# A change to a kernel

A Trainium2 kernel in raw Bass. Each change is traced through the code before it is run; then its result is given, and at the end why.

## The inputs

From the reference program:

~~~python
D_MODEL = 1024
BATCH = 1
SEQ = 2048
DEPTH = 1
DEC_BATCH = 8
DEC_SEQ = 4
PAST_LEN = 16384
PAGE_SIZE = 128
D_MIX = D_MODEL
CONV_CH = D_MIX // 2
CONV_WIDTH = 31
CONV_GROUPS = 4
MLSTM_HEADS = 4
MLSTM_WIDTH = D_MIX - CONV_CH
MLSTM_HEAD_DIM = MLSTM_WIDTH // MLSTM_HEADS
MLSTM_CHUNK = 64
D_FF = ((8 * D_MODEL // 3 + 127) // 128) * 128
FFN_CONV_WIDTH = 3
PLE_DIM = 256
EPS = 1e-6
OFF_Q = 2 * CONV_CH
OFF_K = OFF_Q + MLSTM_WIDTH
OFF_V = OFF_K + MLSTM_WIDTH
OFF_O = OFF_V + MLSTM_WIDTH
OFF_I = OFF_O + MLSTM_WIDTH
OFF_F = OFF_I + MLSTM_HEADS
IN_COLS = OFF_F + MLSTM_HEADS
kernel_name = "hymba_conformer_mlstm_convffn_step"
_drawn_inputs = setup_inputs
def setup_inputs(seed: int = 0) -> dict:
    key = jax.random.key(seed)
    ks = jax.random.split(key, 32)
    nrm = jax.random.normal
    f32 = jnp.float32
    def gain(kk, n):
        return 1.0 + 0.05 * nrm(kk, (DEPTH, n), f32)
    return {
        "x_prompt": nrm(ks[0], (BATCH, SEQ, D_MODEL), f32),
        "x_sample": nrm(ks[1], (DEC_BATCH, DEC_SEQ, D_MODEL), f32),
        "p_prompt": nrm(ks[2], (DEPTH, BATCH, SEQ, PLE_DIM), f32),
        "p_sample": nrm(ks[3], (DEPTH, DEC_BATCH, DEC_SEQ, PLE_DIM), f32),
        "state_conv_mix": 0.5 * nrm(ks[4], (DEPTH, DEC_BATCH, CONV_WIDTH - 1, CONV_CH), f32),
        "state_mlstm_C": 0.3 * nrm(ks[5], (DEPTH, DEC_BATCH, MLSTM_HEADS, MLSTM_HEAD_DIM, MLSTM_HEAD_DIM), f32),
        "state_mlstm_n": 0.5 * jnp.abs(nrm(ks[6], (DEPTH, DEC_BATCH, MLSTM_HEADS, MLSTM_HEAD_DIM), f32)),
        "state_mlstm_m": nrm(ks[7], (DEPTH, DEC_BATCH, MLSTM_HEADS), f32),
        "state_conv_ffn": nrm(ks[8], (DEPTH, DEC_BATCH, FFN_CONV_WIDTH - 1, 2 * D_FF), f32),
        "g_mix_pre": gain(ks[9], D_MODEL),
        "w_in": nrm(ks[10], (DEPTH, D_MODEL, IN_COLS), f32) * D_MODEL ** -0.5,
        "b_igate": 0.1 * nrm(ks[11], (DEPTH, MLSTM_HEADS), f32),
        "b_fgate": 3.0 + 0.5 * nrm(ks[12], (DEPTH, MLSTM_HEADS), f32),
        "w_conv_mix": nrm(ks[13], (DEPTH, CONV_WIDTH, CONV_CH), f32) * CONV_WIDTH ** -0.5,
        "b_conv_mix": 0.02 * nrm(ks[14], (DEPTH, CONV_CH), f32),
        "g_conv_norm": gain(ks[15], CONV_CH),
        "b_conv_norm": 0.02 * nrm(ks[16], (DEPTH, CONV_CH), f32),
        "g_mlstm_norm": gain(ks[17], MLSTM_WIDTH),
        "w_out": nrm(ks[18], (DEPTH, D_MIX, D_MODEL), f32) * D_MIX ** -0.5,
        "g_mix_post": gain(ks[19], D_MODEL),
        "g_ffn_pre": gain(ks[20], D_MODEL),
        "w_up": nrm(ks[21], (DEPTH, D_MODEL, 2 * D_FF), f32) * D_MODEL ** -0.5,
        "w_conv_ffn": nrm(ks[22], (DEPTH, FFN_CONV_WIDTH, 2 * D_FF), f32) * FFN_CONV_WIDTH ** -0.5,
        "b_conv_ffn": 0.02 * nrm(ks[23], (DEPTH, 2 * D_FF), f32),
        "w_down": nrm(ks[24], (DEPTH, D_FF, D_MODEL), f32) * D_FF ** -0.5,
        "g_ffn_post": gain(ks[25], D_MODEL),
        "g_ple": gain(ks[26], D_MODEL),
        "w_ple": nrm(ks[27], (DEPTH, PLE_DIM, D_MODEL), f32) * PLE_DIM ** -0.5,
        "w_ple_gate": nrm(ks[28], (DEPTH, D_MODEL, D_MODEL), f32) * D_MODEL ** -0.5,
    }
def setup_inputs(seed=0):
    import zlib
    import numpy as np
    out = dict(_drawn_inputs(seed))
    spreads = {}
    factors = {'b_conv_mix': 2.679, 'b_conv_norm': 4.698, 'b_conv_ffn': 3.649, 'g_ple': 23.189}
    for name, (base, spread) in spreads.items():
        noise = np.random.default_rng([zlib.crc32(name.encode()), seed]).standard_normal(out[name].shape)
        drawn = base * np.exp(spread * noise) if base else spread * noise
        out[name] = jnp.asarray(drawn.astype(out[name].dtype))
    for name, factor in factors.items():
        out[name] = (out[name] * factor).astype(out[name].dtype)
    return out
~~~

## The kernel

This version passes the check below. Parts that the changes do not touch are left out, as marked.

~~~python
from contextlib import ExitStack
import numpy as np
import concourse.bass as bass
from concourse import mybir
ALU = mybir.AluOpType
ACT = mybir.ActivationFunctionType
F32 = mybir.dt.float32
F32R = mybir.dt.float32r
BF16 = mybir.dt.bfloat16
P = 128
D = 1024
KD = D // P
# ... lines 13 to 16 left out
T = TOK // NBLK
# ... lines 18 to 22 left out
CW = 31
CT = 4
H = 4
DF = 2816
FT = DF // P
FH = FT // 2
# ... lines 29 to 31 left out
GROUPS = 108
UNITS = 108
# ... lines 34 to 39 left out
RING = 3
# ... lines 41 to 43 left out
        self.g_upa = G_EARLY + (0 if last else EARLY)
# ... lines 45 to 48 left out
        self.g_fin = self.g_next + (0 if last else LATE)
# ... lines 50 to 53 left out
        self.u_fin = self.u_next + (0 if last else LATE)
AT = {last: Places(last) for last in (False, True)}
# ... lines 56 to 60 left out
    at = AT[last]
# ... lines 62 to 86 left out
        elif g not in (AT[last].g_dna + 1, AT[last].g_dnb + 1):
# ... lines 88 to 109 left out
def source_of(u, last, mid=False):
    if u < FRONT:
        return W_EARLY + u
    if mid and G_OUT <= u < G_EARLY + TAIL:
        return W_EARLY + u - G_OUT if u < G_OUT + TAIL else u - FRONT - TAIL
    if u < G_EARLY:
        return u - FRONT
    if last:
        return u - FRONT if u < AT[True].u_fin else fin_row(u - AT[True].u_fin)
    if u < G_EARLY + EARLY:
        return W_EARLY + u - G_EARLY
    if u < AT[False].u_next:
        return u - FRONT - EARLY
    return W_LATE + u - AT[False].u_next if u < AT[False].u_fin else fin_row(u - AT[False].u_fin)
# ... lines 124 to 166 left out
class Signal:
    def __init__(self, sem, per, ring=0, unit=1):
        self.sem, self.per, self.ring, self.unit = sem, per, ring, unit
    def done(self, blk, k):
        return blk * (self.per * self.unit) + (self.ring + k) * self.unit
    def free(self, blk, j):
        return blk * (self.per * self.unit) + (j + 1) * self.unit
def hymba_layer(nc, t):
    ctx = ExitStack()
    with ctx:
        def sb(name, shape, dt=F32):
            return ctx.enter_context(nc.sbuf_tensor(name, shape, dt))
        def signal(name, per, ring=0, unit=1):
            return Signal(ctx.enter_context(nc.semaphore(name)), per, ring, unit)
        with nc.sbuf_tensor("f_split", [P, FH, 2, T], F32R) as f:
            pass
        f_room = sb("f_room", [P, FH * 2 * T])
# ... lines 184 to 189 stand in the diff
        temp_room = sb("temp_room", [P, 8 * T])
        mix_room = sb("mix_room", [P, 2970])
        qkv = sb("qkv", [P, 2, 3, T])
        sig_o = sb("sig_o", [P, H, T])
# ... lines 194 to 225 left out
        ext = temp_room[:, 0:4 * 434].rearrange("p (r s t) -> p r s t", r=2, s=2)
# ... lines 227 to 232 left out
        gelu_out = mix_room[:, 0:3 * 434].rearrange("p (r t) -> p r t", r=3)
# ... lines 234 to 248 left out
        def x_next(i, mid=False):
# ... lines 250 to 269 left out
        ident_room = out_room[:, 2 * T + KD * P:2 * T + KD * P + P]
        sel_room = out_room[:, 2 * T + KD * P + P:2 * T + KD * P + P + H * P].rearrange("p (h e) -> p h e", h=H)
        w_gates = out_room[:, 2 * T:2 * T + KD * P].rearrange("p (k e) -> p k e", e=P)
        t_dec = small[0:H, 72:80]
# ... lines 274 to 280 stand in the diff
        s_states = signal("s_states", 0, unit=16)
        s_late = signal("s_late", 0, unit=16)
        s_setup = signal("s_setup", 0)
        s_ready = signal("s_ready", 0)
# ... lines 285 to 288 left out
        s_w = [signal(f"s_w{i}", UNITS // RING, unit=16) for i in range(RING)]
        s_kept = [signal(f"s_kept{i}", 0, unit=16) for i in range(RING)]
# ... lines 291 to 296 left out
        s_evac = signal("s_evac", GROUPS, ring=2)
# ... lines 298 to 344 left out
        s_dec = signal("s_dec", 0)
        s_decint = signal("s_decint", 0)
        s_cnew = signal("s_cnew", 0)
        s_cout = [signal(f"s_cout{i}", 0, unit=16) for i in range(H)]
        s_fext = signal("s_fext", FT)
        s_fconv = signal("s_fconv", FT, ring=2)
        s_fgelu = signal("s_fgelu", FT)
        s_ff = signal("s_ff", FT)
        s_fhi = signal("s_fhi", FT)
# ... lines 354 to 373 left out
        w_kept = nc.dram_tensor("w_kept", [UNITS, P, 2 * KD * P], F32, kind="Internal").ap()
# ... lines 375 to 378 left out
        def _(sp):
            homes = {"vecs": vecs[:, :], "ident": ident[:, :]}
            late_homes = {"reset": reset[:, :, :], "w_gates": out_room[:, 2 * T:2 * T + KD * P], "b_gates": b_gates, "m_dec0": m_dec0}
            sp.dma_start(x_next_a, t["x"][0, :, 0:4]).then_inc(s_xna.sem, 16)
            sp.dma_start(x_next_b, t["x"][0, :, 4:8]).then_inc(s_xnb.sem, 16)
            for name, home in homes.items():
                sp.dma_start(home, t["consts"][name]).then_inc(s_const.sem, 16)
            def split_done(r):
                u = split_at(r)
                sp.wait_ge(s_w[u % RING].sem, s_w[u % RING].done(0, u // RING + 1))
            def load_raw(r):
                for part, cols in enumerate(raw_parts):
                    if r >= RAW:
                        u = split_at(r - RAW)
                        sp.wait_ge(s_w[u % RING].sem, s_w[u % RING].done(0, u // RING + 1) - (0 if part else 8))
                    sp.dma_start(w_raw[:, r % RAW, cols], t["w_units"][source_of(split_at(r), False)][:, cols]).then_inc(
                        s_raw[r % RAW][part].sem, 16)
            def keep(r):
                split_done(r)
                u = split_at(r)
                sp.dma_start(w_kept[source_of(u, False)], w[:, u % RING, :, :].bitcast(F32).rearrange("p s e -> p (s e)")).then_inc(
                    s_kept[u % RING].sem, 16)
            def kept(u):
                sp.wait_ge(s_kept[u % RING].sem, 16 * stores_before(u))
            def used(blk, last, u):
                back = UNITS if u < FRONT else 0
                ends, parts, _ = UNIT_ENDS[last and not back]
                if u + back in parts:
                    sp.wait_ge(s_part.sem, s_part.done(blk, parts[u] + 1))
                else:
                    sp.wait_ge(s_proj.sem, s_proj.done(blk, ends[u + back][0] - back + 1))
            def load_split(blk, last, u, mid=False):
                used(blk, last, u - RING)
                sp.dma_start(w[:, u % RING, :, :].bitcast(F32).rearrange("p s e -> p (s e)"), w_kept[source_of(u, last, mid)]).then_inc(
                    s_w[u % RING].sem, 16)
            for r in range(RAW):
                load_raw(r)
            for name, home in late_homes.items():
                sp.dma_start(home, t["consts"][name]).then_inc(s_late.sem, 16)
            for at, row, n in MASK_ROWS:
                sp.dma_start(out_room[at:at + n, 0:2 * T], t["consts"]["mask"][row:row + n]).then_inc(s_late.sem, 16)
                sp.dma_start(ident_room[at:at + n, :], t["consts"]["ident"][row:row + n]).then_inc(s_late.sem, 16)
            for at in PIECES:
                sp.dma_start(sel_room[at:at + H, :, :], t["consts"]["sel"]).then_inc(s_late.sem, 16)
            def load_kept(u):
                kept(u)
                slot, stores = stores_until(source_of(u, False))
                sp.wait_ge(s_kept[slot].sem, 16 * stores)
# ... lines 427 to 429 left out
            for r in range(RAW, SPLITS):
                ready = ready_behind(r)
# ... lines 432 to 444 left out
            def load_next(blk, u):
                sp.wait_ge(s_proj.sem, s_proj.done(blk, UNIT_ENDS[False][0][UNITS + u - RING][0] + 1))
                sp.dma_start(w[:, u % RING, :, :].bitcast(F32).rearrange("p s e -> p (s e)"), w_kept[source_of(u, False, True)]).then_inc(
                    s_w[u % RING].sem, 16)
            keep(SPLITS - 2)
            for u in range(FRONT, FRONT + RING):
# ... lines 451 to 454 left out
            with sp.Fori(1, NBLK - 1) as blk:
                for u in range(FRONT + RING, FRONT + UNITS):
                    load_split(blk, False, u, mid=True)
                for u in range(FRONT, FRONT + RING):
                    load_next(blk, u)
# ... lines 460 to 467 stand in the diff
                    sp.wait_ge(s_row.sem, s_row.done(last_blk, 1))
                    final(t["m_out"], m_row[:, 1:T + 1])
                elif u == at_last.u_fin:
                    sp.wait_ge(s_fconv.sem, s_fconv.done(last_blk, FT))
                    final(t["up_p"], up_tail[:, :, :, :])
                    final(t["up_s"], up_dec[:, :, :, :, :])
            for first, end in Y_PIECES:
                sp.wait_ge(s_fin.sem, s_fin.done(last_blk, end))
                final(t["y"][last_blk, :, first:end], x[:, first:end, :])
            sp.wait_ge(s_end.sem, 16 * (6 + len(Y_PIECES)))
            sp.wait_ge(s_yout.sem, s_yout.done(last_blk - 1, 1))
            for i in range(H):
                sp.wait_ge(s_cout[i].sem, 16)
        @block.gpsimd
        def _(pool):
            def low_part(n, r):
                slot = split_at(r) % RING
                for part, cols in enumerate(raw_parts):
                    pool.wait_ge(s_hi.sem, 2 * n + part + 1)
                    nc.gpsimd.tensor_tensor(w[:, slot, 1, cols], w_raw[:, r % RAW, cols], w[:, slot, 0, cols].bitcast(F32),
                                            ALU.subtract).then_inc(s_w[slot].sem, 8)
# ... lines 489 to 492 left out
        def _(pe):
# ... lines 494 to 496 left out
            def split_product(dst, w_hi, w_lo, a_hi, a_lo, first, last):
                mm(dst, w_hi, a_hi, start=first, stop=False)
                mm(dst, w_hi, a_lo, start=False, stop=False)
                return mm(dst, w_lo, a_hi, start=False, stop=last)
# ... lines 501 to 507 stand in the diff
                        if u != seen:
                            pe.wait_ge(s_w[u % RING].sem, s_w[u % RING].done(blk, u // RING + 1))
                            seen = u
# ... lines 511 to 517 stand in the diff
                        if n == len(blocks) - 1:
                            ins.then_inc(s_proj.sem, 1)
                        elif not last and g in (2 * FRONT - 1, G_EARLY + EARLY - 1):
                            ins.then_inc(s_hread.sem, 1)
                        if then and n in then:
                            then[n]()
            def warm(bank, count):
                for _ in range(count):
                    mm(bank[:, 0:T], sel_b[:, 0, :], mask_b[:, 0, :], start=True, stop=True)
# ... lines 527 to 532 left out
            def norm_total_last(blk, n):
                for sem, at, src in ((s_squse, 8 * n + KD - 1, sq_sum), (s_sq, 8 * n + KD, sq[:, (KD - 1) % 4, :])):
                    pe.wait_ge(sem.sem, sem.done(blk, at))
                    for c in range(NCH):
                        ins = mm(m4[0:LC, c:c + 1], src[:, c * LC:(c + 1) * LC], ones[:, 0:1],
                                 start=(sem is s_squse and c == 0), stop=True, skip_group_check=True)
                ins.then_inc(s_total.sem, 1)
            def next_total(blk):
                pe.wait_ge(s_mixf.sem, s_mixf.done(blk, CT))
                norm_total(blk, 1, sums=m5)
            def norm_spread(blk, n, bank=m3):
                    pe.wait_ge(s_rstd.sem, s_rstd.done(blk, n + 1))
                    for c in range(NCH):
                        ins = nc.tensor.transpose(bank[:, c * LC:(c + 1) * LC], rstd[0:LC, c:c + 1].to_broadcast((LC, P)),
                                                  ident[0:LC, 0:LC])
                    ins.then_inc(s_rb.sem, 1)
            def gates(then=None):
                    for k in range(KD):
                        ins = split_product(m0[0:GATES, 0:T], wg[:, 0, k, :], wg[:, 1, k, :], h[:, k, 0, :], h[:, k, 1, :],
                                            k == 0, k == KD - 1)
                        if k == KD - 1:
# ... lines 554 to 563 stand in the diff
            norm_spread(0, 0, bank=m2)
            for _ in range(5):
                mm(m0[:, 0:T], stack[:, 0:P], stack[:, :], start=True, stop=True)
            two_groups(0, False, 0, h, lambda n: pe.wait_ge(s_h.sem, s_h.done(0, n + 1)))
            for i in range(FRONT):
                if i > 1:
                    group(0, False, i, h)
# ... lines 571 to 573 left out
            def program(blk, last, mid=False):
                L = LL if last else LC
                first = not last and not mid
                def wait_h(m):
                    return lambda n: pe.wait_ge(s_h.sem, s_h.done(blk, 8 * m + n + 1))
# ... lines 579 to 586 left out
                def conv_to_tokens(c):
                    bank = m4 if first and c < CT - 1 else m5
# ... lines 589 to 597 left out
                def mix_to_features(i):
# ... lines 599 to 601 left out
                    bank = ({5: m4, 6: m2, 7: m3} if last else {1: m2, 3: m2, 5: m2, 6: m3} if mid else {5: m2, 6: m3}).get(i, m5)
# ... lines 603 to 620 left out
                def head_a(i):
# ... lines 622 to 632 left out
                    pe.wait_ge(s_evac.sem, s_evac.done(blk, 12 + 3 * i + 3))
# ... lines 634 to 684 left out
                def decode_state(i):
                    for dst, values in ((m0, wv_dec_a[0:SAMP, 0:3, :]), (m2, wv_dec_a[0:SAMP, 3:6, :]),
                                        (m3 if i < H - 1 else m1, wv_dec_b[0:SAMP, :, :])):
                        ins = mm(dst[:, 0:values.shape[1] * E1], k_dec, values, start=True, stop=True)
                    ins.then_inc(s_dec.sem, 1)
# ... lines 690 to 695 left out
                n_next, n_mix, n_ffn, n_post, n_ple = (None, 1, 2, 3, 4) if last else (1, 2, 3, 4, 5)
                m_next, m_ffn, m_again, m_ple = (None, 1, None, 2) if last else (1, 2, 3, 4)
                hf_next = 1
                turns = TURNS_LAST if last else TURNS
                for what, i in MIX_MID if mid else MIX_FIRST if first else MIX_LAST:
                    if what == "g":
                        turn = None if first else {turns["T1"]: conv_to_tokens, turns["T2"]: mix_to_features}.get(i)
                        then = {}
# ... lines 704 to 719 left out
                    elif what == "early":
                        group(blk, last, early_at(i, mid), h, None if i else wait_h(m_next), None,
# ... lines 722 to 728 left out
                    elif what == "half":
                        group(blk, last, out_at(i, mid), f, wait_mix if i == 0 else None, (0, CT))
                    elif what == "more":
                        group(blk, last, out_at(i, mid), f, wait_mix if i == 0 else None, (CT, KD - 1))
                    elif what == "rows":
                        row_columns()
                    elif what == "rest":
                        for g in range(2):
                            group(blk, last, G_OUT + g, f, None if g else wait_mix, (i, i + 1))
# ... lines 738 to 748 left out
                def spread_of(n):
                    return lambda: norm_spread(blk, n)
                def total_of(n):
                    return lambda: norm_total(blk, n)
                if last:
                    warm(m0, 4)
                for i in range(KD):
                    then = None
                    if first and i == 3:
                        then = {1: lambda: norm_total(blk, n_next, sums=m5), 5: lambda: norm_spread(blk, n_next, bank=m2)}
# ... lines 759 to 769 stand in the diff
                        then = {0: {3: total_of(n_mix), 5: spread_of(n_mix)}, 4: {1: total_of(n_ffn), 6: spread_of(n_ffn)}}
                    for i in range(TAIL if mid else 0, EARLY):
                        group(blk, last, early_at(i, mid), h, wait_h(m_next) if i == 0 else None, None,
# ... lines 773 to 783 stand in the diff
                        pe.wait_ge(s_f.sem, s_f.done(blk, half * FH + n + 1))
                    group(blk, last, down, f, wait_f, (0, FH - 1))
                    group(blk, last, down + 1, f, None, (0, FH - 1))
                    for i in range(KD):
                        group(blk, last, down + i, f, wait_f if i == 0 else None, (FH - 1, FH) if i < 2 else None)
                if not last:
                    then = {0: {4: total_of(n_post), 6: spread_of(n_post)}}
                    for i in range(LATE):
                        group(blk, last, at.g_next + i, h, wait_h(m_again) if i == 0 else None, None, then.get(i))
                    gates(None if first else {5: total_of(n_ple)})
                pe.wait_ge(s_plo.sem, s_plo.done(blk, 1))
                for n, (kind, i) in enumerate(FIN):
                    if kind == "ple":
                        group(blk, last, at.g_fin + n, p_last if last else f[:, KD:KD + PLE])
                        if first and i == 1:
                            norm_total(blk, n_ple)
                        elif i == (3 if first else 0) and not last:
                            norm_spread(blk, n_ple)
                        elif i == 1 and last:
                            norm_total(blk, n_post)
# ... lines 804 to 813 stand in the diff
        @block.scalar
        def _(act):
            fn = nc.scalar.activation
            act.sem_inc(s_evac.sem, s_evac.ring)
            act.sem_inc(s_yout.sem, s_yout.unit)
            act.wait_ge(s_setup.sem, SETUP)
            def high_part(u):
                r = SPLIT_NTH[u]
                for part, cols in enumerate(raw_parts):
                    act.wait_ge(s_raw[r % RAW][part].sem, 16 * (r // RAW + 1))
                    if u >= RING and part == 0:
                        act.wait_ge(s_kept[u % RING].sem, 16 * stores_before(u))
                    fn(w[:, u % RING, 0, cols], w_raw[:, r % RAW, cols], ACT.Copy).then_inc(s_hi.sem, 1)
# ... lines 827 to 837 left out
            def square(blk, n, i, src):
                act.wait_ge(s_squse.sem, s_squse.free(blk, 8 * n + i))
                fn(sq[:, i % 4, :], src, ACT.Square).then_inc(s_sq.sem, 1)
# ... lines 841 to 843 left out
            def high_h(blk, nth, m, i, dst, src):
                if nth is not None:
                    act.wait_ge(s_hf.sem, s_hf.done(blk, 8 * nth + i + 1))
                fn(dst[:, i, 0, :], src, ACT.Copy).then_inc(s_hhi.sem, 1)
            def front_group(blk, nth, i, split):
                g = i if not nth else early_at(i, 0 < blk) if i < EARLY else AT[False].g_next + i - EARLY
                src, c = projected(blk, g), i // 2
                if i < EARLY:
                    if i % 2 == 0:
                        act.wait_ge(s_gluuse.sem, s_gluuse.free(blk, 4 * nth + c))
                        fn(glu_v[:, c % 2, :], src, ACT.Copy).then_inc(s_evac.sem, 1)
                    else:
                        fn(glu_s[:, c % 2, :], src, ACT.Sigmoid).then_inc(s_evac.sem, 1)
                else:
                    fn(sig_o[:, i - EARLY, :], src, ACT.Sigmoid).then_inc(s_evac.sem, 1)
                split_next(blk, split, g)
            def gate_rows(blk, nth):
# ... lines 861 to 863 left out
                fn(row_f, m0[32:32 + H, 0:T], ACT.Identity, bias=b_gates[32:32 + H, :]).then_inc(s_astep.sem, 1)
# ... lines 865 to 883 left out
            for name, home in state_homes:
                act.dma_start(home, t[name]).then_inc(s_states.sem, 16)
            act.wait_ge(s_late.sem, 16 * n_late)
            fn(wg[:, 0, :, :], w_gates[:, :, 0:GATES], ACT.Copy).then_inc(s_gate_hi.sem, 1)
# ... lines 888 to 900 left out
            def program(blk, last, split=False):
# ... lines 902 to 904 left out
                n_next, n_mix, n_ffn, n_post, n_ple = (None, 1, 2, 3, 4) if last else (1, 2, 3, 4, 5)
                hf_next, hf_ffn, hf_ple = (None, 1, 2) if last else (1, 2, 3)
                m_next, m_ffn, m_again, m_ple = (None, 1, None, 2) if last else (1, 2, 3, 4)
                def mix_group(g):
                    i, n = divmod(g - 12, 3)
                    src = projected(blk, g)
                    fn(qkv[:, i % 2, n, :], src, ACT.Copy,
                       scale=float(P) ** -0.5 if n == 0 else 1.0).then_inc(s_evac.sem, 1)
# ... lines 913 to 925 left out
                def conv_tokens(tiles):
                    for c in tiles:
                        act.wait_ge(s_t1.sem, s_t1.done(blk, c + 1))
                        bank = m4 if split and c < CT - 1 else m5
                        fn(conv_tok[0:LC, c, :, :], bank[0:LC, 0:NCH * P].rearrange("p (n e) -> p n e", e=P),
                           ACT.Copy).then_inc(s_ctok.sem, 1)
# ... lines 932 to 950 left out
                def store_state(i):
                    act.wait_ge(s_cnew.sem, i + 1)
                    act.dma_start(t["c_s"][i], c_dec[i]).then_inc(s_cout[i].sem, 16)
# ... lines 954 to 960 left out
                def high_mix(i):
                    act.wait_ge(s_mixf.sem, s_mixf.done(blk, i + 1))
                    fn(f[:, i, 0, :], mixf[:, i % 4, :], ACT.Copy).then_inc(s_mixhi.sem, 1)
                def head_a(i):
# ... lines 965 to 977 left out
                    if last:
# ... lines 979 to 981 left out
                        fn(v1[0:SAMP, 4, 0:P], m4[0:SAMP, P:2 * P], ACT.Copy).then_inc(s_vdec.sem, 1)
# ... lines 983 to 1005 left out
                def next_squares(tiles):
                    for k in tiles:
# ... lines 1008 to 1011 left out
                        act.wait_ge(s_squse.sem, s_squse.free(blk, 8 * n_next + k + 1))
# ... lines 1013 to 1086 left out
                for i in range(KD):
# ... lines 1088 to 1093 left out
                    fn(out[:, i, :], src, ACT.Copy).then_inc(s_evac.sem, 1)
                    if not last:
# ... lines 1096 to 1098 left out
                        act.wait_ge(s_evac.sem, s_evac.done(blk, g + 1))
# ... lines 1100 to 1114 left out
                def ffn_high(tiles):
                    for i in tiles:
# ... lines 1117 to 1121 left out
                        high_h(blk, hf_ffn, m_ffn, i, h, hf[:, i % 4, :])
                act.dma_start(p_raw, t["p"][blk]).then_inc(s_p.sem, 16)
                def last_high(i, gain, dst, first):
                    act.wait_ge(s_xres.sem, s_xres.done(blk, first + i + 1))
                    at_gain = VEC[gain] + i
                    fn(dst[:, i, 0, :], x[:, i, :], ACT.Copy, scale=vecs[:, at_gain:at_gain + 1]).then_inc(s_hhi.sem, 1)
                def last_tiles(n, gain, dst, first, done=0):
                    for i in range(done):
# ... lines 1130 to 1135 stand in the diff
                def last_factor(n):
                    act.wait_ge(s_rb.sem, s_rb.done(blk, n + 1))
                    fn(r_last, m3[:, 0:T], ACT.Copy).then_inc(s_rlast.sem, 1)
                root(blk, n_mix, total=2 if last else 3)
                if last:
                    last_tiles(n_ffn, "g_ffn_pre", h, 0)
                    root(blk, n_ffn, total=3)
                    last_factor(n_ffn)
# ... lines 1144 to 1170 left out
                def up_pair(j, g):
                    s = ext[:, j % 2]
                    act.wait_ge(s_fconv.sem, s_fconv.free(blk, j))
                    fn(s[:, :, 0:2], up_tail[:, j, :, :], ACT.Copy)
                    if last:
                        dec = s[:, :, 2 + TP:434].rearrange("p s (b r) -> p s b r", r=2 + DEC_S)
                        for n in range(2):
                            ins = fn(dec[:, n, :, 0:2], up_dec[:, j, n, :, :], ACT.Copy)
                        ins.then_inc(s_tails.sem, 1)
                        if j % FH:
                            gelu(j - 1)
                        return
                    for n in range(2):
                        src = projected(blk, g + n)
                        fn(s[:, n, 2:2 + T], src, ACT.Copy).then_inc(s_evac.sem, 1)
                        split_next(blk, split, g + n)
                        if n == 0 and j % FH:
                            gelu(j - 1)
# ... lines 1189 to 1198 stand in the diff
                        up_pair(j, up + 2 * (j - first))
                        if j > first:
                            if last and j - 1 == KD:
                                act.wait_ge(s_cout[H - 1].sem, 16)
                            high_f(j - 1)
                    gelu(first + FH - 1)
                    if split:
                        unit = at.u_dnb if half else at.u_dna
                        act.wait_ge(s_part.sem, s_part.done(blk, UNIT_ENDS[False][1][unit] + 1))
                        high_part(unit + RING)
                    high_f(first + FH - 1)
                    if last and half:
                        act.wait_ge(s_p.sem, s_p.done(blk, 1))
                        act.wait_ge(s_proj.sem, s_proj.done(blk, down))
                        fn(p_last[:, :, 0, :], p_raw, ACT.Copy).then_inc(s_phi.sem, 1)
                    for i in range(KD):
                        src = projected(blk, down + i)
                        if last and i == 0:
                            act.wait_ge(s_evac.sem, s_evac.done(blk, down))
                        if half == 0:
                            fn(out[:, i, :], src, ACT.Copy).then_inc(s_evac.sem, 1)
# ... lines 1220 to 1223 left out
                        fn(hf[:, i % 4, :], src, ACT.Copy).then_inc(s_evac.sem, 1)
# ... lines 1225 to 1243 left out
                def finish(n):
                    kind, i = FIN[n]
                    src = projected(blk, at.g_fin + n)
                    if kind == "ple" and last:
                        fn(ple_last(i), src, ACT.Copy).then_inc(s_evac.sem, 1)
                    elif kind == "ple":
                        act.wait_ge(s_xres.sem, s_xres.done(blk, KD + i + 1))
                        fn(ple_t[:, i, :], src, ACT.Copy).then_inc(s_evac.sem, 1)
                    elif last:
                        act.wait_ge(s_evac.sem, s_evac.done(blk, at.g_fin + n + 1))
                        fn(sig_t[:, i % 2, :], sig_t[:, i % 2, :], ACT.Sigmoid).then_inc(s_sig.sem, 1)
                    else:
                        if i >= 2:
                            act.wait_ge(s_fin.sem, s_fin.done(blk, i - 1))
                        fn(sig_t[:, i % 2, :], src, ACT.Sigmoid).then_inc(s_evac.sem, 1)
# ... lines 1259 to 1273 left out
                else:
# ... lines 1275 to 1277 left out
                    fn(f[:, KD:KD + PLE, 0, :], p_raw, ACT.Copy).then_inc(s_phi.sem, 1)
# ... lines 1279 to 1311 left out
        def _(dve):
# ... lines 1313 to 1331 left out
            def program(blk, last, next_last=False, first=False, opening=False):
# ... lines 1333 to 1337 left out
                n_next, n_mix, n_ffn, n_post, n_ple = (None, 1, 2, 3, 4) if last else (1, 2, 3, 4, 5)
                hf_next, hf_ffn, hf_ple = (None, 1, 2) if last else (1, 2, 3)
                m_next, m_ffn, m_again, m_ple = (None, 1, None, 2) if last else (1, 2, 3, 4)
# ... lines 1341 to 1345 left out
                def after(n):
                    dve.wait_ge(s_step.sem, s_step.done(blk, before + n))
# ... lines 1348 to 1356 left out
                def sum_squares(n, tiles):
                    for i in tiles:
                        if i == 0:
                            continue
                        dve.wait_ge(s_sq.sem, s_sq.done(blk, 8 * n + i + 1))
                        if i > 1:
                            dve.wait_ge(s_squse.sem, s_squse.done(blk, 8 * n + i))
                        tile = sq_next[i % 3] if mid and n == n_next else sq[:, i % 4, :]
                        none = sq_next[0] if mid and n == n_next else sq[:, 0, :]
                        v.tensor_tensor(sq_sum, none if i == 1 else sq_sum, tile,
                                        ALU.add).then_inc(s_squse.sem, 2 if i == 1 else 1)
# ... lines 1368 to 1385 left out
                def normalise_next(m, tiles):
                    for i in tiles:
                        v.scalar_tensor_tensor(x_next(i, mid), x_next(i, mid), col("g_mix_pre", i),
                                               (m5 if mid else m2)[:, 0:T], ALU.mult, ALU.mult).then_inc(s_hf.sem, 1)
# ... lines 1390 to 1410 left out
                def add_residual_last(n, gain, n_after, m, low_gain, dst):
# ... lines 1412 to 1416 left out
                    def add(i):
                        after(marks[i])
# ... lines 1419 to 1421 left out
                    for i in range(1, KD + 2):
# ... lines 1423 to 1425 left out
                            add(i - 1)
                        if i >= 2:
                            dve.wait_ge(s_hhi.sem, s_hhi.done(blk, 8 * m + i - 1))
# ... lines 1429 to 1435 stand in the diff
                        after(n)
                    dve.wait_ge(s_evac.sem, s_evac.done(blk, early_at(2 * c + 1, mid) + 1 if nth else 2 * c + 2))
                    a, s = glu_v[:, c % 2, :], glu_s[:, c % 2, :]
# ... lines 1439 to 1445 left out
                def conv(pair, lst, nth, marks, taps):
                    n = TP if lst else T
                    for k in taps:
                        for c in (2 * pair, 2 * pair + 1):
                            acc, wt = cv[:, c, :], col("w_conv_mix", c * CW + k)
# ... lines 1451 to 1471 left out
                def tap_first(c, k, last_of):
                    bank = (m1, m3, m4, m5)[c]
                    end = BANK_END[c]
                    home, kept = (bank[:, 0:T] if k < n else cv[:, c, :] for n in (end, end + 1))
# ... lines 1476 to 1537 left out
                if first:
                    sum_squares(0, range(KD))
                    inverse_root(0)
                    for part, cols in enumerate(raw_parts):
                        dve.wait_ge(s_hi.sem, part + 1)
                        v.tensor_tensor(w[:, 0, 1, cols], w_raw[:, 0, cols], w[:, 0, 0, cols].bitcast(F32),
                                        ALU.subtract).then_inc(s_w[0].sem, 8)
# ... lines 1545 to 1671 left out
                def head_c(i, between=()):
# ... lines 1673 to 1675 left out
                    v.tensor_tensor(h_tok[0:L, i, 3, :], m1[0:L, 0:E1], inter[0:L, 3, :], ALU.add).then_inc(s_cuse.sem, 1)
# ... lines 1677 to 1683 left out
                    if last:
                        if i < H - 1:
                            decayed = state_decay(i)
# ... lines 1687 to 1697 left out
                def state_add(i):
                    dve.wait_ge(s_dec.sem, i + 1)
                    for src, b0, nb in ((m0, 0, 3), (m2, 3, 3), (m3 if i < H - 1 else m1, 6, 2)):
                        ins = v.tensor_tensor(c_dec[i][:, b0:b0 + nb, :], c_dec[i][:, b0:b0 + nb, :],
                                              src[:, 0:nb * E1].rearrange("p (b e) -> p b e", e=E1), ALU.add)
                    ins.then_inc(s_cnew.sem, 1)
# ... lines 1704 to 1707 left out
                def mixed(i):
                    dve.wait_ge(s_t2.sem, s_t2.done(blk, 4 + i + 1))
                    bank = ((m5, m4, m2, m3) if last else (m5, m2, m3, m5))[i]
# ... lines 1711 to 1818 left out
                    low_mix(6)
                    mixed(3)
                    low_mix(7)
                    glu(0, next_last, 1)
# ... lines 1823 to 1830 stand in the diff
                    dve.wait_ge(s_rb.sem, s_rb.done(blk, n_next + 1))
                    normalise_next(m_next, range(4))
                    sum_squares(n_mix, range(3))
                    normalise_next(m_next, range(4, KD))
                    sum_squares(n_mix, range(3, KD))
                inverse_root(n_mix)
# ... lines 1837 to 1844 stand in the diff
                    if not mid:
                        glu(0, next_last, 1)
                    glu(1, next_last, 1)
                    inverse_root(n_ffn)
                    normalise_first(n_ffn, m_ffn, "g_ffn_pre", 4)
                    glu(2, next_last, 1)
                    normalise_rest(m_ffn, "g_ffn_pre", h, 4)
                    glu(3, next_last, 1)
                    dve.wait_ge(s_gluuse.sem, s_gluuse.done(blk, 8))
                def results_last(g):
                    dve.wait_ge(s_proj.sem, s_proj.done(blk, g + 1))
                    dve.wait_ge(s_evac.sem, s_evac.done(blk, g))
                    return bank_of(g, True)
                def up_last(j, g):
                    s = ext[:, j % 2]
                    if j == 0:
                        dve.wait_ge(s_rlast.sem, 1)
                    dve.wait_ge(s_tails.sem, j + 1)
                    for n in range(2):
                        src = results_last(g + n)
                        dec = s[:, n, 2 + TP:434].rearrange("p (b r) -> p b r", r=2 + DEC_S)
                        v.tensor_tensor(s[:, n, 2:2 + TP], src[:, 0:TP], r_last[:, 0:TP], ALU.mult)
                        v.tensor_tensor(dec[:, :, 2:2 + DEC_S], src[:, TP:T].rearrange("p (b r) -> p b r", r=DEC_S),
                                        r_last[:, TP:T].rearrange("p (b r) -> p b r", r=DEC_S),
# ... lines 1869 to 1877 stand in the diff
                    for k in range(3):
                        for n in range(2):
                            wt = col("w_conv_ffn", (2 - k) * 2 * FT + n * FT + j)
                            src, dst = s[:, n, 2 - k:2 - k + wide], acc[n][:, 0:wide]
                            if k == 0:
                                ins = v.tensor_scalar(dst, src, wt, col("b_conv_ffn", n * FT + j), ALU.mult, ALU.add)
                            else:
                                after(marks[n])
# ... lines 1886 to 1889 left out
                                marks[n] = mark(ins)
                    if last:
                        for n in range(2):
# ... lines 1893 to 1902 stand in the diff
                                             for a in (val, gate))
                        v.tensor_tensor(gate[:, 0:TP], val[:, 0:TP], gate[:, 0:TP], ALU.mult)
                        v.tensor_tensor(gate[:, TP:T].rearrange("p (b r) -> p b r", r=DEC_S), val_dec, gate_dec,
                                        ALU.mult).then_inc(s_ff.sem, 1)
                    else:
# ... lines 1908 to 1914 stand in the diff
                        return
                    r, slot = SPLIT_NTH[u], u % RING
                    for part, cols in enumerate(raw_parts):
                        dve.wait_ge(s_hi.sem, 2 * r + part + 1)
                        v.tensor_tensor(w[:, slot, 1, cols], w_raw[:, r % RAW, cols], w[:, slot, 0, cols].bitcast(F32),
                                        ALU.subtract).then_inc(s_w[slot].sem, 8)
                def low_parts(g):
                    for u in USED_UP[False][g]:
                        if u not in (at.u_dna, at.u_dnb):
                            low_part(u + RING)
# ... lines 1925 to 1953 left out
                for i in range(KD):
                    dve.wait_ge(s_evac.sem, s_evac.done(blk, at.g_dnb + i + 1))
# ... lines 1956 to 1977 left out
                for n, (kind, i) in enumerate(FIN):
                    if kind == "ple":
                        continue
                    if last:
                        src = results_last(at.g_fin + n)
                        v.tensor_tensor(sig_t[:, i % 2, :], src[:, 0:T], r_last, ALU.mult).then_inc(s_evac.sem, 1)
                        dve.wait_ge(s_sig.sem, i + 1)
                    else:
                        dve.wait_ge(s_evac.sem, s_evac.done(blk, at.g_fin + n + 1))
# ... lines 1987 to 2009 left out
def kernel(**inputs):
# ... lines 2011 to 2022 left out
    order = [c + 4 * s for c in range(4) for s in range(2)] + [20 + c for c in range(4)]
# ... lines 2024 to 2043 left out
    for name, at in VEC.items():
        val = a[name][0]
        if val.ndim == 2:
            if name == "w_conv_mix":
                val = val.reshape(CW, CT, P).transpose(1, 0, 2)
            cols = val.reshape(-1, P).T
        else:
            cols = val.reshape(-1, P).T
# ... lines 2052 to 2110 left out
~~~

## The check

Each version is built for the chip and then run in the instruction-level simulator with its race detector on. The run must end, and the outputs must be finite and agree with the reference within bounds. A version can fail by a data race, a semaphore race, a deadlock, NaN or inf, wrong values, a read of memory that it has not written, or a refusal by the build. The simulator fills memory that was never written with NaN and refuses most reads of bytes that still belong to an earlier tile. The race detector takes semaphore waits and drains, with what follows from them, as order. Queue order serves between TensorE's matmuls and transposes, except in the row-tile case below; on another engine it does not order a compute instruction's write after an earlier compute instruction's read, whatever the distance. It also counts as data races, when nothing orders them, two engines on one PSUM bank and 32-partition quadrant, reads included; two matmuls from different row tiles of one tiling mode into one bank and quadrant; and two Pool instructions in which different Q7 cores both read or both write the same 16 partitions, the cores being counted from each operand's start partition. A wait on an engine's compute instruction covers its earlier compute instructions. Most reads of SBUF or PSUM bytes last written under another tensor's name are refused, padding included.

## Change 1, to the kernel above

~~~diff
--- before.py
+++ after.py
@@ -184,6 +184,8 @@
         h = sb("h_split", [P, KD, 2, T], F32R)
         w = sb("w_split", [P, RING, 2, KD * P], F32R)
         wg = sb("wg_split", [P, 2, KD, GATES], F32R)
+        with nc.sbuf_tensor("w_spare", [P, 2, KD * P], F32R) as w_spare:
+            pass
         w_raw = sb("w_raw", [P, RAW, KD * P])
         x = sb("x_resid", [P, KD, T])
         out_room = sb("out_room", [P, KD * T])
@@ -274,7 +276,11 @@
         proj = [ctx.enter_context(nc.psum_tensor(f"proj{i}", [P, 512], F32)) for i in range(2)]
         m0, m1, m2, m3, m4, m5 = (ctx.enter_context(nc.psum_tensor(f"m{i}", [P, 512], F32)) for i in range(6))
         facc = ((m0, m2), (m1, m5), (m3, m4))
-        extra = {AT[True].g_upa + 2: m5, AT[True].g_upa + 3: m1, AT[True].g_fin + KD + 2: m5, AT[True].g_fin + KD + 3: m1}
+        extra = {first + n: bank for first in (AT[True].g_upa, AT[True].g_fin + KD)
+                 for n, bank in ((2, m5), (3, m1), (4, m0), (5, m2))}
+        def facc_of(j, last):
+            return facc[2 - j % 3 if last else j % 3]
+        spare = (AT[True].g_upa + 3, AT[True].u_fin + 5)
         def bank_of(g, last):
             return extra.get(g, proj[g % 2]) if last else proj[g % 2]
         s_const = signal("s_const", 0, unit=16)
@@ -460,8 +466,16 @@
             last_blk, at_last = NBLK - 1, AT[True]
             def final(dst, src):
                 sp.dma_start(dst, src).then_inc(s_end.sem, 16)
+            def load_spare(u):
+                sp.wait_ge(s_dec.sem, H)
+                sp.wait_ge(s_cout[2].sem, 16)
+                sp.wait_ge(s_w[u % RING].sem, s_w[u % RING].done(last_blk, (u - RING) // RING + 1))
+                sp.dma_start(w_spare[:, :, :].bitcast(F32).rearrange("p s e -> p (s e)"), w_kept[source_of(u, True)]).then_inc(s_w[u % RING].sem, 16)
             for u in range(FRONT + RING, UNITS):
-                load_split(last_blk, True, u)
+                if u in spare:
+                    load_spare(u)
+                else:
+                    load_split(last_blk, True, u)
                 if u == at_last.g_upa + 6:
                     sp.wait_ge(s_cst.sem, s_cst.done(last_blk, H))
                     final(t["c_p"], c_carry[:, :, :])
@@ -501,7 +515,7 @@
             def group(blk, last, g, act, ready=None, part=None, then=None, bank=None):
                     blocks = blocks_of(g, last)
                     if (part is None or part[0] == 0) and not (last and g in extra) and bank is None:
-                        pe.wait_ge(s_evac.sem, s_evac.free(blk, g - 2 if last and g - 2 in extra else g))
+                        pe.wait_ge(s_evac.sem, s_evac.free(blk, g - 4 if last and g - 2 in extra else g))
                     seen = None if part is None or part[0] == 0 else blocks[part[0] - 1][0]
                     for n in range(*(part or (0, len(blocks)))):
                         u, b = blocks[n]
@@ -511,7 +525,8 @@
                         if ready:
                             ready(n)
                         cols = slice(b * P, b * P + P)
-                        ins = split_product((bank or bank_of(g, last))[:, 0:T], w[:, u % RING, 0, cols], w[:, u % RING, 1, cols],
+                        home = w_spare[:, :, :] if last and u in spare else w[:, u % RING, :, :]
+                        ins = split_product((bank or bank_of(g, last))[:, 0:T], home[:, 0, cols], home[:, 1, cols],
                                             act[:, n, 0, :], act[:, n, 1, :], n == 0, n == len(blocks) - 1)
                         if (g, n) in UNIT_ENDS[last][2]:
                             ins.then_inc(s_part.sem, 1)
@@ -554,10 +569,13 @@
                             ins.then_inc(s_gates.sem, 1)
                         if then and k in then:
                             then[k]()
-            def two_groups(blk, last, g, act, ready):
-                for n in range(KD):
-                    group(blk, last, g, act, ready, (n, n + 1))
-                    group(blk, last, g + 1, act, None, (n, n + 1))
+            def two_groups(blk, last, g, act, ready, third=None):
+                for n in range(KD if third is None else KD + third):
+                    if n < KD:
+                        group(blk, last, g, act, ready, (n, n + 1))
+                        group(blk, last, g + 1, act, None, (n, n + 1))
+                    if third is not None and n >= third:
+                        group(blk, last, g + 2, act, None, (n - third, n - third + 1))
             for _ in range(8):
                 mm(m0[:, 0:T], stack[:, 0:P], stack[:, :], start=True, stop=True)
             norm_total(0, 0, sums=m5)
@@ -759,11 +777,12 @@
                     group(blk, last, out_at(i, mid), f, wait_mix if i == 0 else None,
                           (KD - 1, KD) if i < 2 else (CT, KD) if first and i == 2 else None, then,
                           bank=m0 if first and i == 2 else None)
+                    if last and i == 3:
+                        decode_state(H - 1)
                 if last:
-                    decode_state(H - 1)
                     norm_total_last(blk, n_mix)
                     norm_spread(blk, n_mix)
-                    warm(m5, 14)
+                    warm(m5, 10)
                 else:
                     then = {0: {3: total_of(n_mix), 5: spread_of(n_mix)}, 4: {4: total_of(n_ffn)}, 5: {1: spread_of(n_ffn)}}
                     if mid:
@@ -773,11 +792,10 @@
                               then.get(i - TAIL if mid else i))
                 for half, (up, down) in enumerate(((at.g_upa, at.g_dna), (at.g_upb, at.g_dnb))):
                     if half == 0:
-                        two_groups(blk, last, up, h, wait_h(m_ffn))
+                        two_groups(blk, last, up, h, wait_h(m_ffn), 1 if last else None)
                         if last:
-                            group(blk, last, up + 2, h, then={2: total_of(n_ffn), 5: spread_of(n_ffn)})
                             pe.wait_ge(s_cnew.sem, H)
-                            group(blk, last, up + 3, h)
+                            group(blk, last, up + 3, h, then={1: total_of(n_ffn), 4: spread_of(n_ffn)})
                     for g in range(up + ((4 if last else 2) if half == 0 else 0), up + 2 * FH):
                         group(blk, last, g, h)
                     def wait_f(n):
@@ -804,10 +822,10 @@
                         elif i == 2 and last:
                             norm_spread(blk, n_post)
                     elif i == 0:
-                        two_groups(blk, last, at.g_fin + n, f, wait_h(m_ple))
-                    elif i == 2 and last:
-                        group(blk, last, at.g_fin + n, f, then={2: total_of(n_ple), 5: spread_of(n_ple)})
-                    elif i > 1:
+                        two_groups(blk, last, at.g_fin + n, f, wait_h(m_ple), 4 if last else None)
+                    elif i == 3 and last:
+                        group(blk, last, at.g_fin + n, f, then={1: total_of(n_ple), 4: spread_of(n_ple)})
+                    elif i > (2 if last else 1):
                         group(blk, last, at.g_fin + n, f)
             for blk in range(NBLK):
                 program(blk, blk == NBLK - 1, 0 < blk < NBLK - 1)
@@ -1130,6 +1148,9 @@
                         square(blk, n, i, x[:, i, :])
                     for i in range(done, KD):
                         last_high(i, gain, dst, first)
+                        if i < 4:
+                            square(blk, n, i, x[:, i, :])
+                    for i in range(4, KD):
                         square(blk, n, i, x[:, i, :])
                 def table(func, at):
                     fn(small[:, 314 + at:315 + at], eps, func)
@@ -1189,10 +1210,10 @@
                 def gelu(j):
                     act.wait_ge(s_fext.sem, s_fext.done(blk, j + 1))
                     wide = 432 if last else T
-                    fn(gelu_out[:, j % 3, 0:wide], facc[j % 3][0][:, 0:wide], ACT.Gelu_apprx_tanh).then_inc(s_fgelu.sem, 1)
+                    fn(gelu_out[:, j % 3, 0:wide], facc_of(j, last)[0][:, 0:wide], ACT.Gelu_apprx_tanh).then_inc(s_fgelu.sem, 1)
                 def high_f(j):
                     act.wait_ge(s_ff.sem, s_ff.done(blk, j + 1))
-                    fn(f[:, j % FH, 0, :], facc[j % 3][1][:, 0:T], ACT.Copy).then_inc(s_fhi.sem, 1)
+                    fn(f[:, j % FH, 0, :], facc_of(j, last)[1][:, 0:T], ACT.Copy).then_inc(s_fhi.sem, 1)
                 for half, (up, down) in enumerate(((at.g_upa, at.g_dna), (at.g_upb, at.g_dnb))):
                     first = half * FH
                     for j in range(first, first + FH):
@@ -1429,7 +1450,7 @@
                             v.scalar_tensor_tensor(dst[:, i - 2, 1, :], x[:, i - 2, :], col(low_gain, i - 2),
                                                    dst[:, i - 2, 0, :].bitcast(F32), ALU.mult,
                                                    ALU.subtract).then_inc(s_h.sem, 1)
-                            sum_squares(n_after, [i - 2])
+                    sum_squares(n_after, range(KD))
                 def glu(c, lst, nth):
                     if c == 0:
                         n = mark(v.tensor_copy(a_ext[:, :, 0:CW - 1], a_ext[:, :, T:T + CW - 1]))
@@ -1823,8 +1844,13 @@
                 if last:
                     decayed = state_decay(H - 1)
                     dve.wait_ge(s_cout[0].sem, 16)
-                if last or mid:
-                    sum_squares(n_mix, range(KD - 1 if last else KD))
+                if last:
+                    sum_squares(n_mix, range(4))
+                    after(decayed)
+                    state_add(H - 1)
+                    sum_squares(n_mix, range(4, KD - 1))
+                elif mid:
+                    sum_squares(n_mix, range(KD))
                 else:
                     sum_squares(n_next, range(KD))
                     inverse_root(n_next)
@@ -1837,8 +1863,6 @@
                 dve.wait_ge(s_x.sem, s_x.done(blk, 1))
                 if last:
                     add_residual_last(n_mix, "g_mix_post", n_ffn, m_ffn, "g_ffn_pre", h)
-                    after(decayed)
-                    state_add(H - 1)
                     inverse_root(n_ffn)
                 else:
                     add_residual(n_mix, "g_mix_post", n_ffn)
@@ -1869,9 +1893,9 @@
                                         ALU.mult).then_inc(s_evac.sem, 1)
                 def conv_ffn(j):
                     wide = 432 if last else T
-                    s, acc = ext[:, j % 2], facc[j % 3]
+                    s, acc = ext[:, j % 2], facc_of(j, last)
                     g = at.g_upa + 2 * j if j < FH else at.g_upb + 2 * (j - FH)
-                    if last:
+                    if last and j % FH == 0:
                         up_last(j, g)
                     dve.wait_ge(s_evac.sem, s_evac.done(blk, g + 2))
                     marks = [None, None]
@@ -1893,10 +1917,12 @@
                             dec = s[:, n, 2 + TP:434].rearrange("p (b r) -> p b r", r=2 + DEC_S)
                             v.tensor_copy(up_dec[:, j, n, :, :], dec[:, :, DEC_S:])
                         v.tensor_copy(up_tail[:, j, :, :], s[:, :, TP:TP + 2]).then_inc(s_fconv.sem, 1)
+                        if (j + 1) % FH:
+                            up_last(j + 1, g + 2)
                     else:
                         v.tensor_copy(up_tail[:, j, :, :], s[:, :, T:T + 2]).then_inc(s_fconv.sem, 1)
                 def gated(j):
-                    val, gate = gelu_out[:, j % 3], facc[j % 3][1]
+                    val, gate = gelu_out[:, j % 3], facc_of(j, last)[1]
                     dve.wait_ge(s_fgelu.sem, s_fgelu.done(blk, j + 1))
                     if last:
                         val_dec, gate_dec = (a[:, TP:432].rearrange("p (b r) -> p b r", r=2 + DEC_S)[:, :, 2:]
@@ -1908,7 +1934,7 @@
                         v.tensor_tensor(gate[:, 0:T], val[:, 0:T], gate[:, 0:T], ALU.mult).then_inc(s_ff.sem, 1)
                 def low_f(j):
                     dve.wait_ge(s_fhi.sem, s_fhi.done(blk, j + 1))
-                    v.tensor_tensor(f[:, j % FH, 1, :], facc[j % 3][1][:, 0:T], f[:, j % FH, 0, :].bitcast(F32),
+                    v.tensor_tensor(f[:, j % FH, 1, :], facc_of(j, last)[1][:, 0:T], f[:, j % FH, 0, :].bitcast(F32),
                                     ALU.subtract).then_inc(s_f.sem, 1)
                 def low_part(u):
                     if not opening or SPLIT_NTH.get(u) not in SPLIT_ON_VECTOR:
~~~

### Trace

1. The hunks, in diff order.
   - `w_spare` names 2*KD*P words (8 KiB per partition) at the place where `w_raw` starts.
   - `extra` grows to m5, m1, m0, m2 for two runs of groups; `facc_of` reverses the bank pairs in the last block; `spare` names two units.
   - SP: `load_spare` replaces `load_split` for those units.
   - PE: the `s_evac` wait uses `g - 4`; weights may come from `w_spare`; `two_groups` gains a third group; `decode_state(H - 1)` moves to after output group 3; `warm` shrinks to 10; the norm hooks move.
   - ACT: squares of tiles 4..7 follow all the high parts; bank names in `gelu` and `high_f` change.
   - DVE: `sum_squares` moves behind the low parts; `state_add(H - 1)` moves earlier; `up_last(j + 1)` runs at the end of `conv_ffn(j)`.

2. Who writes `w_spare` before it is read? The DMA in `load_spare` writes all 8 KiB as `w_spare[:, :, :].bitcast(F32)`, and PE reads `home[:, 0, cols]` and `home[:, 1, cols]` under the same name. PE first waits `s_w[u % RING]` for `done(blk, u // RING + 1)`, and the DMA adds 16 there. Name and data are in order.

3. Can two DMAs share one `s_w` count? `load_spare` first waits for `(u - RING) // RING + 1`, so unit u-3 has landed in full before the increment for u can start. The Trainium skill's DMA page warns that two DMAs in flight on one semaphore can fill each other's count; this wait prevents that. The next load on that semaphore is u+3, behind `used(u)`, and PE has finished u by then.

4. Does the second spare load overwrite the first while it is being read? The units are `g_upa + 3` and `u_fin + 5`. Before the latter, SP has issued `u_fin + 4`, behind `used(u_fin + 1)`, which is long after group `g_upa + 3`. PE completes matmuls in program order, so that read is over.

5. Which old users share the bytes? The waits are `s_dec >= 4` and `s_cout[2] >= 16`, which fit decode operands and `c_dec[2]`. The homes of `c_dec`, `wv_dec_a`, `p_raw`, `r_last` and the value of RAW are left out. The load of `c_dec[1]` would not be covered by `s_cout[2]`, but nothing printed puts it there. This remains a residual risk, not a finding.

6. Does SP block PE by waiting there? Before unit `g_upa + 3`, SP has issued everything through `g_upa + 2`. `s_dec` reaches 4 after output group 3, whose units are earlier. Groups `up`, `up+1`, `up+2` use the three ring slots and the fourth uses the spare. In the final part, 16 ple blocks fill two units, so gate i has unit `u_fin + 2 + i`; gates 0, 1, 2 use the ring and gate 3 is `u_fin + 5`. No cycle.

7. Third group, trip by trip. With `third=1`, n=0 runs g and g+1 block 0; n=1 runs their block 1, then g+2 block 0; n=8 runs g+2 block 7. With `third=4`, n=4 starts it and n=11 ends it. Its tile n-third was already waited for. Completion order on `s_proj` stays g, g+1, g+2. In FIN, i=1 and i=2 run nothing further, i=3 has its branch, and i>3 runs plainly, so each group runs once.

8. The free count: `free(blk, j)` is blk*per + j + 1 and stands for evacuations through group j-2. Group up+6 waits `free(up+2)`, so up+0, the previous owner of that proj bank, is out. Group up+7 waits for up+1. Groups up+2..up+5 skip it by lying in m5, m1, m0, m2. The final part behaves the same with KD+6 and KD+7. The count is right.

9. Are m1, m0 and m2 free at up+3, up+4, up+5? `state_add(3)` reads m0, m2, m1, and `pe.wait_ge(s_cnew.sem, H)` stands before up+3. m5 held only PE's `warm`, whose queue order serves. In the final part, `wait_f` on tile 22 has put gelu, gated, high and low reads behind PE.

10. `facc_of` for j = 0, 1, 2 gives (m3,m4), (m1,m5), (m0,m2). For j=0, m3 held the factor; ACT copies it and increments `s_rlast`, which DVE awaits. For j=1, `up_last` reads m5 and m1 and increments `s_evac`; `conv_ffn(1)` waits `s_evac` for g+2 before writing them, so the write after read is ordered. For j=2, m0 and m2 are read from up+4 and up+5 likewise. j=3 returns to m3, m4 with proj inputs. For j=21 the pair is (m3,m4), closed by `wait_f` before `norm_total(n_post)`.

11. Moved `decode_state(3)`: does it write m0, m2, m1 while they are still read? Output group 0 has waited for every mixed tile, and the reads in `mixed` and `head_c` precede those. DVE sums squares 0..3, which need output groups 0..3 only, then waits `s_dec` 4, then sums 4..6. PE groups 4..7 evacuate through ACT, whose tile-4 square waits only for the sum of tiles 0 and 1. `after(decayed)` moves with `state_add`. No cycle, and `norm_total_last` uses m4.

12. Squares: tiles 0..3 are squared beside the highs, 4..7 after all highs. DVE sums only after all eight `s_h`, yet no high part waits for sums of this phase. Square 4 waits for the ring to free, and DVE is by then in `sum_squares`. The value of `done` is in left-out calls; if it is at most 4, each tile is squared once.

13. Does `up_last(j + 1)` inside `conv_ffn(j)` overwrite ext under a reader? It writes slot (j+1)%2, last read by conv j-1. It waits `s_tails` j+2; ACT gives that in `up_pair(j + 1)` after `s_fconv.free(j+1)`, reached when conv j-1 finished. At j=10 no early call is made and j=11 makes its own.

14. Could that same wait be a deadlock? ACT runs `up_pair(j)`, with `gelu(j - 1)`, then `high_f(j - 1)`, then `up_pair(j + 1)`. `high_f(j - 1)` needs `gated(j - 1)`. If DVE calls `gated(j - 1)` before `conv_ffn(j)`, `s_tails` arrives. If it calls it afterwards, both stop at j=1: DVE at `s_tails` 3, ACT at `s_ff` 1. The calling loop is left out. The new placement fits a loop where `gated(j)` follows `conv_ffn(j)`, because `up_last(j + 1)` then fills the time of `gelu(j)`; this cannot be confirmed.

15. Weighing: every printed order closes. The riskiest new access is the DMA into `w_spare`, closed by `sp.wait_ge(s_dec.sem, H)` with `s_cout[2]`; the largest open point is the order of `gated` and `conv_ffn` in step 14, where the failure would be a deadlock. The forecast is a pass.

Verdict before the run: it passes the check (chance of passing: 68 in 100).

### Result

The version passed the check.

## Why change 1 passed

A near version failed with a data race:

~~~text
RaceCondition: Single-core race (core 0)
WRITE(w_spare) without proper synchronization with prior op READ(w_raw) that updates s_cout2 to 16, but this WRITE only waited on s_cout2 >= 0. Both are SDMA packets (numbered per (queue, engine) ring, over the whole run, in the order their producers registered them): prior is packets on HWDGE queue of Activation (qActDynamicHW) engines 0,1,2,3,4,5,6,7,8,9,10,11,12,13,14,15 (#35 on engine 0); current is packets on HWDGE queue of SP (qSPDynamicHW) engines 0,1,2,3,4,5,6,7,8,9,10,11,12,13,14,15 (#706 on engine 0): different DMA queues, and nothing but a waited semaphore orders packets across queu [cut]
[cut]
~~~

From that version to this one:

~~~diff
--- before.py
+++ after.py
@@ -469,4 +469,5 @@
             def load_spare(u):
                 sp.wait_ge(s_dec.sem, H)
+                sp.wait_ge(s_cout[2].sem, 16)
                 sp.wait_ge(s_w[u % RING].sem, s_w[u % RING].done(last_blk, (u - RING) // RING + 1))
                 sp.dma_start(w_spare[:, :, :].bitcast(F32).rearrange("p s e -> p (s e)"), w_kept[source_of(u, True)]).then_inc(s_w[u % RING].sem, 16)
~~~

The riskiest new access is the DMA into `w_spare`. Its bytes start where `w_raw` starts, and in the last block that room still serves other data. The near version's message shows one user: an Activation-queue DMA that reads `w_raw` and raises `s_cout2` to 16. In the code that is `act.dma_start(t["c_s"][i], c_dec[i]).then_inc(s_cout[i].sem, 16)` at i = 2, the store of a decode state.

The near version waited for `s_dec` at H and for the previous unit of the slot, but for nothing on `s_cout2` ("only waited on s_cout2 >= 0"). PE's decode products being finished does not mean that the store has read its source. The one differing line, `sp.wait_ge(s_cout[2].sem, 16)`, makes SP issue the load after the full increment. The store itself follows `act.wait_ge(s_cnew.sem, i + 1)`, so the update of that state is also behind it.

The deciding rule is in the message and in the Trainium skill's DMA page: different queues do not order DMAs against each other, and only the full 16 shows completion. The exact homes in `w_raw` are left out. PE then reads `w_spare` only after its `s_w` wait, and the wait for unit u - 3 keeps two loads from filling one count.

On a chip. No chip run of this version is shown, and a pass in the simulator leaves that open.

The trace in hindsight. The forecast was right. Step 5 decided it: it tied the `s_cout[2]` wait to `c_dec[2]`, which the near run confirms, although it rested on left-out homes.

Step 9 is false in "m5 held only PE's `warm`": `mixed(0)` also takes m5 in the last block, and the mix waits in output group 0 order that read. Step 12 is false in "The value of `done` is in left-out calls" as far as the FFN norm goes: the printed `last_tiles(n_ffn, "g_ffn_pre", h, 0)` takes the default 0, and only for any other call is the value left out. Step 5 is false in "The load of `c_dec[1]` would not be covered": the store that raises `s_cout[2]` waits for `s_cnew` at 3, so it follows `state_add(1)`, which already uses the loaded state.

Step 14 rested on a left-out loop. The pass settles it: `gated(j - 1)` must come before `conv_ffn(j)`, otherwise the stated waits on `s_tails` 3 and `s_ff` 1 would have blocked. The pass also settles step 5's doubt about `c_dec[1]` for the simulator.

To carry over. When a new DMA target is laid over a room that earlier data used, find every DMA that still reads those bytes on another queue, and check that the issuing engine waits for its full completion count, not only for the compute that finished before it.
